# A change to a kernel

A Trainium2 kernel in Tile. Each change is traced through the code before it is run; then its result is given, and at the end why.

## The inputs

From the reference program:

~~~python
D_MODEL = 1024
BATCH = 1
SEQ = 1024
DEPTH = 1
MEM_LEN = 256
EPS = 1e-6
NEG_INF = -1e30
CONV_DIM = D_MODEL
CONV_KERNEL = 31
SSD_INNER = 2 * D_MODEL
SSD_HEAD_DIM = 64
SSD_HEADS = SSD_INNER // SSD_HEAD_DIM
SSD_GROUPS = 4
SSD_STATE = 128
SSD_CONV = 4
SSD_CHUNK = 128
SSD_XBC = SSD_INNER + 2 * SSD_GROUPS * SSD_STATE
ATTN_HEADS = 16
ATTN_KV_HEADS = 4
ATTN_HEAD_DIM = 64
ATTN_DIM = ATTN_HEADS * ATTN_HEAD_DIM
ATTN_KV_DIM = ATTN_KV_HEADS * ATTN_HEAD_DIM
ATTN_WINDOW = 128
ATTN_BLOCK = 128
REL_BUCKETS = 32
REL_MAX_DIST = 128
XATTN_HEADS = 4
XATTN_HEAD_DIM = D_MODEL // XATTN_HEADS
N_BRANCH = 3
MLP_HIDDEN = 4 * D_MODEL
OFF_CONV = 0
OFF_Z = OFF_CONV + 2 * CONV_DIM
OFF_XBC = OFF_Z + SSD_INNER
OFF_DT = OFF_XBC + SSD_XBC
OFF_Q = OFF_DT + SSD_HEADS
OFF_K = OFF_Q + ATTN_DIM
OFF_V = OFF_K + ATTN_KV_DIM
OFF_GATE = OFF_V + ATTN_KV_DIM
IN_COLS = OFF_GATE + N_BRANCH * D_MODEL
kernel_name = "hybrid_conv_ssd_swa_gated_trunk"
~~~

The reference program's inputs, by name, type and shape:

~~~text
x: float32 [1, 1024, 1024]
mem: float32 [1, 256, 1024]
rel_table: float32 [32, 16]
norm_mix: float32 [1, 1024]
w_in: float32 [1, 1024, 11808]
gate_bias: float32 [1, 3, 1024]
conv_dw_w: float32 [1, 31, 1024]
conv_dw_b: float32 [1, 1024]
conv_ln_g: float32 [1, 1024]
conv_ln_b: float32 [1, 1024]
w_conv_out: float32 [1, 1024, 1024]
ssd_conv_w: float32 [1, 4, 3072]
ssd_conv_b: float32 [1, 3072]
ssd_dt_bias: float32 [1, 32]
ssd_A_log: float32 [1, 32]
ssd_D: float32 [1, 32]
ssd_norm_g: float32 [1, 2048]
w_ssd_out: float32 [1, 2048, 1024]
attn_q_norm: float32 [1, 64]
attn_k_norm: float32 [1, 64]
attn_sinks: float32 [1, 16]
w_attn_out: float32 [1, 1024, 1024]
w_mix_out: float32 [1, 1024, 1024]
norm_xattn: float32 [1, 1024]
norm_mem: float32 [1, 1024]
w_xq: float32 [1, 1024, 1024]
w_xkv: float32 [1, 1024, 2048]
xattn_q_norm: float32 [1, 256]
xattn_k_norm: float32 [1, 256]
w_xo: float32 [1, 1024, 1024]
norm_mlp: float32 [1, 1024]
w_mlp_up: float32 [1, 1024, 4096]
w_mlp_down: float32 [1, 4096, 1024]
~~~

## The kernel

This version passes the check below. Parts that the changes do not touch are left out, as marked.

~~~python
import math
from contextlib import ExitStack
import numpy as np
import concourse.bass as bass
import concourse.tile as tile
from concourse import mybir
F32 = mybir.dt.float32
F32R = mybir.dt.float32r
AF = mybir.ActivationFunctionType
ALU = mybir.AluOpType
AX = mybir.AxisListType
PSUM = bass.MemoryType.PSUM
DRAM = bass.MemoryType.DRAM
P = 128
D = 1024
KT = D // P
T = 1024
NT = T // P
M = 256
EPS = 1e-6
NEG = -1e30
NTAP = 31
HPG = 8
# ... lines 24 to 42 left out
def trunk_kernel(tc, w_io):
# ... lines 44 to 46 left out
    with ctx:
        cpool = ctx.enter_context(tc.tile_pool(name="consts", bufs=1))
        wst = ctx.enter_context(tc.tile_pool(name="wstage", bufs=2))
        wp = ctx.enter_context(tc.tile_pool(name="wsplit", bufs=3))
        pg = ctx.enter_context(tc.tile_pool(name="pg", bufs=2, space=PSUM))
        pss = ctx.enter_context(tc.tile_pool(name="pss", bufs=4, space=PSUM))
        dram = ctx.enter_context(tc.tile_pool(name="scratch", bufs=1, space=DRAM))
        class Ordered:
            on = False
            def matmul(self, *a, **k):
                ins = nc.tensor.matmul(*a, **k)
                return tc.keep_in_program_order(ins) if self.on else ins
            def transpose(self, *a, **k):
                ins = nc.tensor.transpose(*a, **k)
# ... lines 61 to 66 left out
        def after(n, fn):
            side.append((steps_done[0] + n, fn))
        def step():
            steps_done[0] += 1
            owed[0] += pace[0]
            if owed[0] >= 1:
                owed[0] -= 1
                next(taps[0], 0)
            for i, (due, fn) in enumerate(side):
                if due <= steps_done[0]:
                    side.pop(i)
                    fn()
                    break
# ... lines 80 to 89 left out
        def C(name, i=0, n=1):
            o, w = _C[name]
            assert i + n <= w
            return cst[:, o + i:o + i + n]
# ... lines 94 to 107 left out
        d_h = dram.tile([8, P, T], F32, name="d_h")
# ... lines 109 to 111 left out
        def wslot(src, first=False, pool_=None, stage=None, tags=("wh", "wl")):
            with ExitStack() as e:
                if not first:
                    e.enter_context(tc.high_priority())
                st = (stage or wst).tile([P, 1024], F32, tag="ws", name="ws", bufs=2 if stage else None)
                if isinstance(src, list):
                    for n, part in enumerate(src):
                        nc.sync.dma_start(
                            st.rearrange("p (k n c) -> p k n c", k=2, n=2)[:, :, n, :],
                            part.rearrange("p (k c) -> p k c", c=256),
                        )
                else:
                    nc.sync.dma_start(st, src)
                wh = (pool_ or wp).tile([P, 1024], F32R, tag=tags[0], name="wh")
                wl = (pool_ or wp).tile([P, 1024], F32R, tag=tags[1], name="wl")
                act.copy(wh, st)
                pool.tensor_sub(wl, st, wh.bitcast(F32))
            return wh, wl
        def wpair(srcs, pool_):
            with tc.high_priority():
                wh = pool_.tile([P, 4, 512], F32R, tag="wh", name="wh2")
                wl = pool_.tile([P, 4, 512], F32R, tag="wl", name="wl2")
                for i, src in enumerate(srcs):
                    c = slice(i * 256, i * 256 + 256)
                    st = wst.tile([P, 1024], F32, tag="ws", name="ws")
# ... lines 137 to 141 left out
        def gemm_steps(slots, xh, xl, nk, pss_):
            for k in range(nk):
                wh, wl = slots(k)
                n = 0
                for stat, movs in ((wh, (xh, xl)), (wl, (xh,))):
                    for mv in movs:
                        for h in range(2):
                            sl = slice(h * 512, h * 512 + 512)
# ... lines 150 to 163 left out
        def ch_slots(src, first=False):
            wh, wl = wslot(src, first)
            return lambda k: (wh[:, k * P:(k + 1) * P], wl[:, k * P:(k + 1) * P])
        def gemm_tm(pss_, xh, xl, tts, slots, n):
            for k in range(KT):
                wh, wl = slots(k)
# ... lines 170 to 181 left out
        def tm_slots(src):
            pair = [wslot(src[i]) for i in range(2)]
            def at(k):
                wh, wl = pair[k // 4]
# ... lines 186 to 200 left out
        def token_rstd(pool_, acc, n, scale, eps, name):
            nt = n // P
            st = pss.tile([P, 512], F32, tag="s", name="ps_st")
            for t in range(nt):
                pe.matmul(st[:, t:t + 1], acc[:, t * P:(t + 1) * P], ones[:, 0:1], start=True, stop=True)
            return rsqrt_small(pool_, st[:, :nt], nt, scale, eps, name)
        def spread(pool_, r, n, name, out, dg=None):
            if dg is None:
                dg = pool_.tile([P, n], F32, tag=name + "_dg", name=name + "_dg")
            nt = n // P
            dve.tensor_mul(
                dg.rearrange("p (a b) -> p a b", b=P), ident.unsqueeze(1).to_broadcast([P, nt, P]),
                r.unsqueeze(2).to_broadcast([P, nt, P]),
            )
            for o in range(0, n, 512):
                po = pss.tile([P, 512], F32, tag="s", name="ps_bs")
                pe.matmul(po, ones, dg[:, o:o + 512], start=True, stop=True)
                act.copy(out[:, o:o + 512], po)
# ... lines 219 to 223 left out
        with ExitStack() as s1:
# ... lines 225 to 275 left out
            with ExitStack() as sc:
                xp = sc.enter_context(tc.tile_pool(name="xin", bufs=1))
                x2 = sc.enter_context(tc.tile_pool(name="xin2", bufs=2))
# ... lines 279 to 282 left out
                for k in range(KT):
# ... lines 284 to 293 left out
                    else:
                        sq = x2.tile([P, T], F32, tag="xsq", name="xsq")
# ... lines 296 to 303 left out
                for k in range(KT):
# ... lines 305 to 310 left out
                    else:
                        sq = x2.tile([P, M], F32, tag="msq", name="msq")
# ... lines 313 to 318 left out
                fps.append([pss.tile([P, 512], F32, tag="s", name="ps_s") for h in range(2)])
                for k in range(KT):
                    if k == KT - 1:
                        rx = token_rstd(xp, xacc, T, 1.0 / D, EPS, "xn")
                    for i in range(NRAW):
                        wh, wl = first[i](k)
                        for h in range(2):
                            sl = slice(h * 512, h * 512 + 512)
# ... lines 327 to 364 left out
                wk = sc.enter_context(tc.tile_pool(name="wkv", bufs=1))
                after(3, normalise)
                after(26, raw_gates)
                for s in range(4):
                    ps = pg.tile([P, T], F32, tag="g", name="ps_kv").rearrange("p (a b) -> p a b", b=512)
                    for kp in range(4):
                        wh, wl = wslot(
                            [w_io["w_xkv"][s * 2 + n, kp // 2][:, kp % 2 * 512:kp % 2 * 512 + 512] for n in range(2)],
                            pool_=wk if (s * 4 + kp) % 4 == 0 else None, stage=wk if kp % 2 else None,
# ... lines 374 to 419 left out
            taps[0] = convolve(taps_open.enter_context(tc.tile_pool(name="taps", bufs=1, side="right")))
            with ExitStack() as sc:
                w5 = sc.enter_context(tc.tile_pool(name="w512", bufs=3))
                tk = sc.enter_context(tc.tile_pool(name="tokens", bufs=2))
                def tm512(src, s, done):
                    ws = [wpair([src[s * 2 + i, h] for i in range(2)], w5) for h in range(2)]
                    for t2 in range(NT // 2):
                        ps = pg.tile([P, T], F32, tag="g", name="ps_tm").rearrange("p (a b) -> p a b", b=512)
                        for j in range(2):
                            tt = slice((t2 * 2 + j) * P, (t2 * 2 + j + 1) * P)
                            for k in range(KT):
                                wh, wl = (w[:, k % 4, :] for w in ws[k // 4])
                                pe.matmul(ps[:, j, :], uh[:, k, tt], wh, start=k == 0, stop=False)
                                pe.matmul(ps[:, j, :], uh[:, k, tt], wl, start=False, stop=False)
                                pe.matmul(ps[:, j, :], ul[:, k, tt], wh, start=False, stop=k == KT - 1)
                                if k % 2:
                                    step()
                        done(t2, ps)
                def heads_norm(tok, n):
                    sq = tk.tile([P, 2, n * 64], F32, tag="qsq", name="qsq", bufs=1)
                    act.activation(sq, tok, AF.Square)
                    ss = tk.tile([P, 2 * n], F32, tag=f"qss{n}", name="qss")
                    t4 = lambda ap: ap.rearrange("p a (h d) -> p (a h) d", d=64)
                    dve.tensor_reduce(ss, t4(sq), AX.X, ALU.add)
                    r = rsqrt_small(tk, ss, 2 * n, 1.0 / 64, EPS, f"qr{n}")
                    dve.tensor_mul(t4(tok), t4(tok), r.unsqueeze(2).to_broadcast([P, 2 * n, 64]))
                def to_channels(tok, n, dst, gcol, then):
# ... lines 447 to 457 left out
                    for j2 in range(n // 2):
                        after(TURN + j2, lambda j2=j2: piece(j2))
                def keys_values(t2, ps):
                    v = tk.tile([P, 2, 256], F32, tag="c4k", name="vtok")
                    act.copy(v, ps[:, :, 256:])
                    nc.sync.dma_start(d_v[t2 * 2:t2 * 2 + 2].rearrange("a p c -> p a c"), v)
# ... lines 464 to 467 left out
                    def dst():
                        kc.append(tk.tile([P, 2, 256], F32, tag="c4k", name="kch"))
                        return kc[0].rearrange("p j (a t) -> p j a t", a=2)
                    def store():
                        nc.sync.dma_start(d_k[:, :, t2 * 256:t2 * 256 + 256].rearrange("j p t -> p j t"), kc[0])
                    to_channels(tok, 2, dst, C("k_g"), store)
                qg8 = tk.tile([P, 1], F32, name="qg8", bufs=1)
                dve.tensor_scalar(qg8, C("q_g"), 0.125, None, ALU.mult)
                def queries_of(half):
                    def done(t2, ps):
# ... lines 478 to 481 left out
                        def dst():
                            if not qc:
                                qc.append(tk.tile([P, 2, 4, P], F32, tag="c4k", name="qch"))
                            return qc[0].rearrange("p a j t -> p j a t")
                        def store():
                            for a in range(2):
                                nc.sync.dma_start(d_q[t2 * 2 + a][:, half * 4:half * 4 + 4, :], qc[0][:, a, :, :])
                        to_channels(tok, 4, dst, qg8, store)
                    return done
                def z_of(g):
                    def done(t2, ps):
                        th = tk.tile([P, 2, 512], F32, tag="t4k", name="zth", bufs=3)
                        act.activation(th, ps, AF.Tanh, scale=0.5)
                        dve.scalar_tensor_tensor(th, th, 1.0, ps, ALU.add, ALU.mult)
                        nc.sync.dma_start(d_z[g * 4 + t2], th.rearrange("p a b -> p (a b)"))
# ... lines 497 to 501 left out
                nc.sync.dma_start(tb[:, 1, :], w_io["w_dt"])
# ... lines 503 to 506 left out
                def steps():
                    pdt = pg.tile([P, T], F32, tag="g", name="ps_dt")[:64]
                    for k in range(KT):
                        for mv in (UH, UL):
                            for h in range(2):
                                sl = slice(h * 512, h * 512 + 512)
                                pe.matmul(
                                    pdt[:, sl], tr[:, k, :], mv(k)[:, sl], start=k == 0 and mv is UH,
                                    stop=k == KT - 1 and mv is UL,
                                )
                        step()
                    dtT = tk.tile([P, T], F32, tag="t4k", name="dt_T", bufs=3)[:64]
                    act.copy(dtT, pdt)
                    after(4, lambda: softplus(dtT))
                def softplus(dtT):
# ... lines 522 to 531 left out
                    dve.tensor_add(v3, pd.rearrange("p (c h) -> p c h", h=32), row(C("dt_b", 0, 32)))
                    dve.tensor_scalar(z, v, -1.0, None, ALU.mult)
# ... lines 534 to 537 left out
                    dve.tensor_scalar(s, s, -1.0, None, ALU.mult)
# ... lines 539 to 544 left out
                    dve.tensor_scalar(z, q, 1.0 / (2 * NTERM + 1), 1.0 / (2 * NTERM - 1), ALU.mult, ALU.add)
# ... lines 546 to 550 left out
                    dve.scalar_tensor_tensor(dts, z, 2.0, v, ALU.mult, ALU.add)
                    aa = tb[:, 3, :32]
                    act.activation(aa, C("a_log", 0, 32), AF.Exp)
                    dve.scalar_tensor_tensor(
                        e.rearrange("p (c h) -> p c h", h=32), dts.rearrange("p (c h) -> p c h", h=32), -1.0,
                        row(aa), ALU.mult, ALU.mult,
                    )
                    after(32, sums)
                def sums():
# ... lines 560 to 563 left out
                    after(8, decays)
# ... lines 565 to 579 left out
                nc.sync.dma_start(rel, w_io["rel"])
# ... lines 581 to 591 left out
                after(8, distances)
                pace[0] = 0.6
                glu(1)
                tm512(w_io["w_kv"], 0, keys_values)
                glu(2)
                tm512(w_io["w_q"], 0, queries_of(0))
                glu(3)
                tm512(w_io["w_q"], 1, queries_of(1))
                glu(4)
                tm512(w_io["w_z"], 0, z_of(0))
                steps()
                glu(5)
                tm512(w_io["w_z"], 1, z_of(1))
                glu(6)
                tm512(w_io["w_z"], 2, z_of(2))
                glu(7)
                tm512(w_io["w_z"], 3, z_of(3))
                drain()
            with ExitStack() as sc:
                fs = sc.enter_context(ExitStack())
                ys = sc.enter_context(ExitStack())
                sp = ys.enter_context(tc.tile_pool(name="ssd", bufs=1, side="right"))
                fp = fs.enter_context(tc.tile_pool(name="fill", bufs=2))
# ... lines 615 to 621 left out
                def conv4(ct, out=None):
                    ps = gemm_ch(ch_slots(w_io["w_ch"][16 + ct]), UH, UL, KT, T)
# ... lines 624 to 626 left out
                    act.activation(a, v, AF.Identity, bias=C("c4_b", ct), scale=C("c4_w", ct * 4 + 3))
                    for s in range(1, 4):
                        dve.scalar_tensor_tensor(
                            a[:, s:], v[:, :T - s], C("c4_w", ct * 4 + 3 - s), a[:, s:], ALU.mult, ALU.add
# ... lines 631 to 633 left out
                    dve.scalar_tensor_tensor(out, v, 1.0, a, ALU.add, ALU.mult)
                    return out
                def to_tok(src, dst, behind=None):
# ... lines 637 to 641 left out
                    for o in range(2):
                        after(TURN_TOK + o, lambda o=o: piece(o))
                def cb_of(ctt, o):
                    pcb = pss.tile([P, 512], F32, tag="s", name="ps_cb")
                    for i in range(4):
                        tk = slice((o * 4 + i) * P, (o * 4 + i + 1) * P)
# ... lines 648 to 652 left out
                def core(g, ctt):
# ... lines 654 to 666 left out
                    def prepare(c):
                        hs = slice(c * 32 + g * HPG, c * 32 + (g + 1) * HPG)
# ... lines 669 to 671 left out
                        dve.tensor_mul(h3(xd), h3(xtok[:, c, :]), hb(dts[:, hs]))
                        xe = None
                        if c < NT - 1:
                            xe = fp.tile([P, GCOL], F32, tag="xe", name="xe")
                            pool.tensor_mul(h3(xe), h3(xtok[:, c, :]), hb(dtd[:, hs]))
                        pool.tensor_mul(h3(xtok[:, c, :]), h3(xtok[:, c, :]), hb(C("d_skip", g * HPG, HPG)))
# ... lines 678 to 683 left out
                def run(g, ctt, ops, exps, prepare):
# ... lines 685 to 687 left out
                    for c in range(NT):
                        fill(3)
                        hs = slice(c * 32 + g * HPG, c * 32 + (g + 1) * HPG)
# ... lines 691 to 693 left out
                        if c:
                            if c < NT - 1:
                                dec = fp.tile([P, GCOL], F32, tag="dec", name="dec", bufs=1)
                                pool.tensor_mul(h3(dec), h3(state), hb(cdec[:, hs]))
# ... lines 698 to 713 left out
                        if c:
                            yo = fp.tile([P, GCOL], F32, tag="yo", name="yo", bufs=1)
                            dve.tensor_mul(h3(yo), h3(pyo), hb(ecs[:, hs]))
# ... lines 717 to 721 left out
                def finish(g):
                    s1_ = sp.tile([P, NT], F32, tag="yss1", name="yss1")
                    for t2 in range(NT // 2):
                        zt = sp.tile([P, T], F32, tag="zt", name="zt", bufs=2).rearrange("p (a b) -> p a b", b=512)
                        nc.sync.dma_start(zt, d_z[g * 4 + t2].rearrange("p (a b) -> p a b", b=512))
                        y = xtok[:, t2 * 2:t2 * 2 + 2, :]
                        dve.tensor_mul(y, y, zt)
                        for j in range(2):
                            t = t2 * 2 + j
                            junk = sp.tile([P, GCOL], F32, tag="yjunk", name="yjunk")
                            act.activation(junk, y[:, j, :], AF.Square, accum_out=s1_[:, t:t + 1])
                    r = rsqrt_small(sp, s1_, NT, 1.0 / GCOL, 4 * EPS, "yr")
                    for tt in range(NT):
                        dve.tensor_scalar(xtok[:, tt, :], xtok[:, tt, :], r[:, tt:tt + 1], None, ALU.mult)
                    yts = {}
                    def piece(j, o):
# ... lines 738 to 741 left out
                        act.activation(yts[j][:, o * 512:(o + 1) * 512], ps, AF.Copy, scale=C("norm_g", g * 4 + j))
                        turned_y.append((g * 4 + j, o))
                        if o:
                            nc.sync.dma_start(d_yb[g * 4 + j], yts[j])
                    for j in range(4):
                        for o in range(2):
                            after(TURN_Y + j * (4 if g < 3 else 2) + o, lambda j=j, o=o: piece(j, o))
# ... lines 749 to 751 left out
                def turn_b(ctt):
                    to_tok(bt, btok)
                    for o in range(2):
                        after(TURN_TOK + o, lambda o=o: cb_of(ctt, o))
# ... lines 756 to 758 left out
                for g in range(4):
# ... lines 760 to 765 left out
                    for c in range(2):
                        after(2 + 4 * c, lambda c=c: do.exps(c))
# ... lines 768 to 778 left out
                ap_ = sc.enter_context(tc.tile_pool(name="attn", bufs=1))
                nsink = ap_.tile([P, 16], F32, name="nsink")
                dve.tensor_scalar(nsink, C("sinks", 0, 16), -1.0, None, ALU.mult)
# ... lines 782 to 803 left out
                at = sc.enter_context(tc.tile_pool(name="attn2", bufs=2))
                def scores(n, half):
# ... lines 806 to 811 left out
                    for p2 in range(2):
                        if p2:
                            yield
                        banks = [pss.tile([P, 512], F32, tag="s", name="ps_lg") for j in range(2)]
                        for q in range(2):
                            pr = p2 * 2 + q
                            for j in range(2):
                                kv = slice(j * 64, j * 64 + 64)
                                pe.matmul(
                                    banks[j][:, q * 256:q * 256 + kn], qn[n][kv, half * 4 + pr, :],
# ... lines 822 to 833 left out
                    sk = slice(half * 8, half * 8 + 8)
                    dve.scalar_tensor_tensor(nm, mx, -1.0, nsink[:, sk], ALU.mult, ALU.min)
# ... lines 836 to 848 left out
                    lgs.append(lg)
                    yield
                def turned(n, half, lg):
                    pTs = {}
                    pTl.append(pTs)
                    for b in range(1 if n == 0 else 0, 2):
                        for j in range(2):
                            pt = pss.tile([P, 512], F32, tag="s", name="ps_pt")
                            transposes(pt, [lg[:, pr * 2 + j, b * P:(b + 1) * P] for pr in range(4)])
                            pTs[b, j] = at.tile([P, 512], F32, tag="pT", name="pT", bufs=8)
                            act.copy(pTs[b, j], pt)
                        yield
# ... lines 861 to 877 left out
                for o in order[:2]:
                    for _ in scores(*o):
                        fill(1)
                fill(4)
                for i, o in enumerate(order):
                    pieces = [turned(*o, lgs[i]), scores(*order[i + 2]) if i + 2 < len(order) else iter(())]
                    for _ in range(2):
# ... lines 885 to 892 left out
        opa = ctx.enter_context(tc.tile_pool(name="opa", bufs=4))
        opb = ctx.enter_context(tc.tile_pool(name="opb", bufs=4))
        hp = ctx.enter_context(tc.tile_pool(name="h", bufs=1))
        ht = [hp.tile([P, T], F32, name=f"ht{i}") for i in range(KT)]
        def pair(pool_):
            return (
                pool_.tile([P, T], F32R, tag="oh", name="oh"), pool_.tile([P, T], F32R, tag="ol", name="ol"),
            )
        def split(pool_, src, scale=None):
            a, b = pair(pool_)
            if scale is None:
                act.copy(a, src)
                dve.tensor_sub(b, src, a.bitcast(F32))
            else:
                act.activation(a, src, AF.Copy, scale=scale)
                dve.scalar_tensor_tensor(b, src, scale, a.bitcast(F32), ALU.mult, ALU.subtract)
            return a, b
# ... lines 910 to 913 left out
        with ExitStack() as sc:
            mp = sc.enter_context(tc.tile_pool(name="merge", bufs=1))
            tp = sc.enter_context(tc.tile_pool(name="mtmp", bufs=2))
            merged = ht
            def load_split(srcs):
                out = []
                for k, s in enumerate(srcs):
                    if k % 3 < 2:
                        y = gp.tile([P, T], F32, tag="glu", name="yin")
                    else:
                        y = tp.tile([P, T], F32, tag="yin", name="yin", bufs=1)
                    nc.sync.dma_start(y, s)
                    out.append(split(opa if k < 4 else opb, y))
                return out
            def branch(parts, wsrc, gate0, first, between=None):
# ... lines 929 to 936 left out
                for i in range(KT):
# ... lines 938 to 943 left out
                    th = tp.tile([P, T], F32, tag="gth", name="gth")
                    nc.sync.dma_start(th, d_th[gate0 + i])
                    if first:
                        dve.scalar_tensor_tensor(merged[i], th, 1.0, ps, ALU.add, ALU.mult)
                    else:
                        dve.scalar_tensor_tensor(th, th, 1.0, ps, ALU.add, ALU.mult)
                        dve.tensor_add(merged[i], merged[i], th)
            branch(load_split([d_yb[i] for i in range(8)]), w_io["w_b0"], 8, True)
            yconv = mp.tile([P, KT, T], F32, name="yconv")
            acc = mp.tile([P, T], F32, name="ln_acc")
            for ct in range(8):
                nc.sync.dma_start(yconv[:, ct, :], d_cv[ct])
                if ct == 1:
                    pool.tensor_add(acc, yconv[:, 0, :], yconv[:, 1, :])
                elif ct > 1:
                    pool.tensor_add(acc, acc, yconv[:, ct, :])
            branch(load_split([d_yb[8 + i] for i in range(8)]), w_io["w_b1"], 8, False)
            onesd = mp.tile([P, P], F32, name="ones_d")
            dve.tensor_scalar(onesd, ones, 1.0 / D, None, ALU.mult)
            mean = mp.tile([P, T], F32, name="ln_mean")
            pr = mp.tile([P, T], F32, name="ln_r")
            def norm_step(i):
                if i == 1:
                    for h in range(2):
                        pm = pss.tile([P, 512], F32, tag="s", name="ps_mean")
                        pe.matmul(pm, onesd, acc[:, h * 512:h * 512 + 512], start=True, stop=True)
                        act.copy(mean[:, h * 512:h * 512 + 512], pm)
                    def centred(ct):
                        y = yconv[:, ct, :]
                        dve.tensor_sub(y, y, mean)
                        if ct == 0:
                            act.activation(acc, y, AF.Square)
                        else:
                            sq = tp.tile([P, T], F32, tag="lnsq", name="lnsq")
                            act.activation(sq, y, AF.Square)
                            pool.tensor_add(acc, acc, sq)
                    for ct in range(8):
                        after(2 + 3 * ct, lambda ct=ct: centred(ct))
                elif i == 5:
                    r = token_rstd(mp, acc, T, 1.0 / D, EPS, "ln")
                    after(4, lambda: spread(mp, r, T, "ln", pr, mean))
                    def scaled(ct):
                        y = yconv[:, ct, :]
                        dve.scalar_tensor_tensor(y, y, C("ln_g", ct), pr, ALU.mult, ALU.mult)
                        th = tp.tile([P, T], F32, tag="lnsq", name="lnth")
                        act.activation(th, y, AF.Tanh, bias=C("ln_b", ct), scale=0.5)
                        act.activation(y, y, AF.Identity, bias=C("ln_b", ct), scale=0.5)
                        dve.scalar_tensor_tensor(y, th, 1.0, y, ALU.add, ALU.mult)
                    for ct in range(8):
                        after(6 + 2 * ct, lambda ct=ct: scaled(ct))
            branch(load_split([d_yc[i] for i in range(8)]), w_io["w_c"], 16, False, norm_step)
            drain()
            parts = [split(opa if ct < 4 else opb, yconv[:, ct, :]) for ct in range(8)]
            branch(parts, w_io["w_a"], 0, False)
        gs.close()
        opc = ctx.enter_context(tc.tile_pool(name="opc", bufs=4))
        xr = ctx.enter_context(tc.tile_pool(name="xr", bufs=1))
        with tc.tile_pool(name="mix", bufs=2) as tp:
            parts = [split(opa if i < 4 else opb, ht[i], 0.5) for i in range(KT)]
            u2 = []
            acc = xr.tile([P, T], F32, tag="acc", name="h_acc")
            def squares(i):
                if i == 0:
                    act.activation(acc, ht[i], AF.Square)
                else:
                    sq = tp.tile([P, T], F32, tag="sq", name="h_sq")
                    act.activation(sq, ht[i], AF.Square)
                    pool.tensor_add(acc, acc, sq)
            for i in range(KT):
                ps = gemm_ch(ch_slots(w_io["w_mix"][i]), hi(parts), lo(parts), KT, T)
                xin = tp.tile([P, T], F32, tag="xin", name="xin")
                nc.sync.dma_start(xin, w_io["xT"][i])
                dve.tensor_add(ht[i], xin, ps)
                if i < 4:
                    u2.append(split(opc, ht[i], C("g_x", i)))
                squares(i)
            for i in range(4, KT):
                u2.append(split(opa, ht[i], C("g_x", i)))
        with ExitStack() as sc:
            qp = sc.enter_context(tc.tile_pool(name="xq", bufs=1))
            q2 = sc.enter_context(tc.tile_pool(name="xq2", bufs=2))
            rx, rx2 = [], []
            def factors():
                rx.append(token_rstd(xr, acc, T, 1.0 / D, EPS, "hx"))
                rx2.append(xr.tile([P, NT], F32, name="rx2"))
                dve.tensor_mul(rx2[0], rx[0], rx[0])
            after(2, factors)
            xg = qp.tile([P, 2], F32, name="xg")
            dve.tensor_scalar(xg, C("xq_g", 0, 2), 1.0 / 16, None, ALU.mult)
            def queries(h, inner=False):
                slots = tm_slots(w_io["w_xq"][h])
                qT = q2.tile([P, 2, T], F32, tag="xqT", name="xqT")
                if h == 0:
                    quads = [pg.tile([P, T], F32, tag="g", name="ps_tm").rearrange("p (a b) -> p a b", b=256) for o in range(2)]
                    for t0 in range(2):
                        tts = range(t0, NT, 2)
                        gemm_tm([quads[t // 4][:, t % 4, :] for t in tts], hi(u2), lo(u2), tts, slots, 256)
                for o in range(2):
                    ps = tm_quad(hi(u2), lo(u2), o, slots) if h else quads[o]
# ... lines 1043 to 1045 left out
                    for i in range(4):
                        junk = qp.tile([P, 256], F32, tag="xjunk", name="xjunk")
                        act.activation(junk, tok[:, i, :], AF.Square, accum_out=ss[:, i:i + 1])
                    rx_ = slice(o * 4, o * 4 + 4)
                    dve.tensor_mul(ss, ss, rx2[0][:, rx_])
                    r = rsqrt_small(q2, ss, 4, 1.0 / 256, EPS, "xr")
                    dve.tensor_mul(r, r, rx[0][:, rx_])
# ... lines 1053 to 1057 left out
                    for d in range(2):
                        after(TURN_XQ + d, lambda d=d, turn=turn: turn(d))
                return qT
            def attend(h, qT, outs, start):
# ... lines 1062 to 1069 left out
                def scores(t2):
                    ps = pss.tile([P, 512], F32, tag="s", name="ps_xl")
                    for j in range(2):
                        tt = t2 * 2 + j
# ... lines 1074 to 1078 left out
                    pr2 = slice(t2 * 2, t2 * 2 + 2)
# ... lines 1080 to 1083 left out
                    pps[t2] = pp
                    for j in range(2):
                        tt = t2 * 2 + j
# ... lines 1087 to 1092 left out
                def turn(t2):
                    if t2 % 2 == 0:
                        pTs[t2 // 2] = qp.tile([P, 2, 512], F32, tag="xpT", name="xpT")
                    pp = pps.pop(t2)
                    pt = pss.tile([P, 512], F32, tag="s", name="ps_xpt")
                    transposes(pt, [pp[:, j, b * P:(b + 1) * P] for b in range(2) for j in range(2)])
                    q_ = (t2 % 2) * 256
                    act.copy(pTs[t2 // 2][:, :, q_:q_ + 256], pt.rearrange("p (a b) -> p a b", b=256))
                def values(o, d):
                    po = pss.tile([P, 512], F32, tag="s", name="ps_xo")
                    for b in range(2):
                        pe.matmul(po, xv[:, b, d * P:d * P + P], pTs[o][:, b, :], start=b == 0, stop=b == 1)
                    a, b_ = outs[d]
                    sl = slice(o * 512, o * 512 + 512)
                    act.copy(a[:, sl], po)
                    dve.tensor_sub(b_[:, sl], po, a[:, sl].bitcast(F32))
                for at, fn, args in (
                    (0, scores, (0,)), (2, scores, (1,)), (5, turn, (0,)), (6, scores, (2,)), (7, turn, (1,)),
                    (8, scores, (3,)), (10, values, (0, 0)), (11, values, (0, 1)), (12, turn, (2,)), (13, turn, (3,)),
                    (15, values, (1, 0)), (16, values, (1, 1)),
                ):
                    after(start + at, lambda fn=fn, args=args: fn(*args))
            def project(parts, slot, i2, j):
                wh, wl = last_slot[0] = slot
                cols = lambda w, k: w[:, k * 256 + j * P:k * 256 + j * P + P]
                ps = gemm_ch(lambda k: (cols(wh, k), cols(wl, k)), hi(parts), lo(parts), 4, T)
                hv = ht[i2 * 2 + j]
                dve.tensor_add(hv, hv, ps)
            last_slot = [None]
            parts0 = [pair(opb) for _ in range(4)]
            qT = queries(0)
            qT1 = queries(1)
            attend(0, qT, parts0[:2], 0)
            qT = queries(2)
            attend(1, qT1, parts0[2:], 1)
            qT3 = queries(3)
            parts1 = [pair(opa) for _ in range(4)]
            attend(2, qT, parts1[:2], 2)
            attend(3, qT3, parts1[2:], 15)
            for i2 in range(4):
                project(parts0, wslot(w_io["w_xo"][0, i2]), i2, 0)
                project(parts0, last_slot[0], i2, 1)
            drain()
        def spare():
            for pool_, tags, n in ((opc, ("oh", "ol"), 4), (opb, ("oh", "ol"), 4), (opd, ("sl",), 3)):
                for tag in tags:
                    for _ in range(n):
                        yield pool_, tag
            for i in (0, 4, 1, 5, 2, 6, 3, 7):
                yield hp, f"ht{i}"
            yield opd, "sl"
        opd = ctx.enter_context(tc.tile_pool(name="opd", bufs=4))
        spares = spare()
        blocks = {}
        def slice_of(name, src):
            pool_, tag = next(spares)
            t = pool_.tile([P, 2, 512], F32R, tag=tag, name="blk")
# ... lines 1150 to 1196 stand in the diff
            dve.tensor_mul(q, q, q)
            rb = xr.tile([P, T], F32, tag="acc", name="rb")
            dg = opa.tile([P, T], F32, tag="ol", name="f_dg")
            f.append(rb)
# ... lines 1201 to 1207 stand in the diff
                nstat[0] += 1
                if n < 6:
                    t = wp.tile([P, 2, 512], F32R, tag=("wh", "wl")[n % 2], name="st")
                else:
                    t = opa.tile([P, 2, 512], F32R, tag="oh", name="st")
# ... lines 1213 to 1220 stand in the diff
                    for q in range(2):
                        w = (wst if q else mp).tile([P, 1024], F32, tag="ws", name="ws", bufs=2)
                        nc.sync.dma_start(w, w_io["w_up"][pr * 2 + q])
                        ws.append(w)
                    a11, a12, a21, a22 = ws[0][:, :512], ws[0][:, 512:], ws[1][:, :512], ws[1][:, 512:]
                    s1, s2, s3 = (mp.tile([P, 512], F32, tag="s", name="s", bufs=3) for _ in range(3))
                    dve.tensor_add(s1, a21, a22)
                    dve.tensor_sub(s2, s1, a11)
                    dve.tensor_sub(s3, a11, a21)
                    st = {}
                    srcs = {1: a11, 2: a12, 4: a22, 5: s1, 6: s2, 7: s3}
                    for j in order:
                        if j == 3:
                            dve.tensor_sub(s2, a12, s2)
                            st[j] = stationary(s2)
                        else:
                            st[j] = stationary(srcs[j])
                banks = {}
                names = {1: "x11", 2: "x21", 3: "x22", 4: "t4", 5: "t1", 6: "t2", 7: "t3"}
                ra, rb_ = (opa.tile([P, T], F32, tag="ol", name="r") for _ in range(2))
                p1 = mp.tile([P, 512], F32, tag="p1", name="p1", bufs=2)
                u2 = mp.tile([P, 512], F32, tag="u2", name="u2")
                u5 = mp.tile([P, 512], F32, tag="u5", name="u5")
                seen = set()
                def square(o):
                    dve.scalar_tensor_tensor(o, o, 0.0, o, ALU.max, ALU.mult)
                for j in order:
                    ps = banks[j] = pss.tile([P, 512], F32, tag="s", name="ps_up")
                    for k in range(4):
                        x = blocks[names[j]][k]
                        wh, wl = (st[j][:, h, k * P:(k + 1) * P] for h in range(2))
                        pe.matmul(ps, wh, x[:, 0, :], start=k == 0, stop=False)
                        pe.matmul(ps, wh, x[:, 1, :], start=False, stop=False)
                        pe.matmul(ps, wl, x[:, 0, :], start=False, stop=k == 3)
                        if k % 2:
                            step()
                    seen.add(j)
                    if j == 1:
                        act.copy(p1, ps)
                    if j in (1, 6) and {1, 6} <= seen:
                        dve.tensor_add(u2, p1, banks[6])
                    if j in (5, 6) and {5, 6} <= seen:
                        dve.tensor_add(u5, u2, banks[5])
                    if j == 7:
                        dve.tensor_add(u2, u2, ps)
                        o = rb_[:, 512:]
                        dve.tensor_add(o, u2, banks[5])
                        square(o)
                    if j == 2:
                        o = ra[:, :512]
                        dve.tensor_add(o, p1, ps)
                        square(o)
                    if j == 3:
                        o = ra[:, 512:]
                        dve.tensor_add(o, u5, ps)
                        square(o)
                        nc.sync.dma_start(d_r[pr * 2], ra)
                    if j == 4:
                        o = rb_[:, :512]
                        dve.tensor_add(o, u2, ps)
# ... lines 1281 to 1288 stand in the diff
                    if q < 2:
                        ps = pg.tile([P, T], F32, tag="g", name="ps_d")
                        outs.append([ps[:, :512], ps[:, 512:]])
                    else:
                        outs.append([pss.tile([P, 512], F32, tag="s", name="ps_d2") for h in range(2)])
                hs = []
                for blk in range(8):
                    slots = []
                    for i2 in range(2):
                        if blk % 2:
# ... lines 1299 to 1332 stand in the diff
def _tm(w):
    n = w.shape[1]
    return np.ascontiguousarray(w.reshape(2, 4, P, n // 256, 256).transpose(3, 0, 2, 1, 4)).reshape(n // 256, 2, P, 1024)
def _kb(w):
    k, n = w.shape
    return np.ascontiguousarray(w.reshape(k // 512, 4, P, n // 256, 256).transpose(0, 3, 2, 1, 4)).reshape(k // 512, n // 256, P, 1024)
def _cols(v):
    return np.ascontiguousarray(v.reshape(-1, P).T)
def _rows(v):
    return np.ascontiguousarray(np.broadcast_to(v.reshape(1, -1), (P, v.size)))
def _matrices():
    m = np.zeros((P, NMAT), np.float32)
    m[:, IDENT:IDENT + P] = np.eye(P)
    m[:, TRI:TRI + P] = np.triu(np.ones((P, P)))
    m[127, SEL:SEL + P] = 1
    m[:, ONES:ONES + P] = 1
    for i in range(P):
        dist = 127 - i
        if dist < 16:
            b = dist
        else:
            b = 16 + int(np.float32(np.log(np.float32(dist) / np.float32(16))) / np.float32(math.log(8.0)) * np.float32(16))
            b = min(b, 31)
        m[b, HOT + i] = 1
    return m
def pack(inputs):
    g = {k: np.asarray(v) for k, v in inputs.items()}
    w_in = g["w_in"][0]
    heads = lambda w, order: w.reshape(D, -1, 64)[:, order].reshape(D, -1)
    q = heads(w_in[:, 7200:8224], HEAD_ORDER)
    wc = g["w_attn_out"][0].reshape(16, 64, D)[HEAD_ORDER].reshape(D, D)
# ... lines 1364 to 1377 left out
    return {
# ... lines 1379 to 1389 left out
        "w_b0": _ch(g["w_ssd_out"][0][:D]),
        "w_b1": _ch(g["w_ssd_out"][0][D:]),
# ... lines 1392 to 1395 left out
        "w_xo": _kb(g["w_xo"][0]),
# ... lines 1397 to 1399 left out
def build(nc, packed):
    io = {k: nc.dram_tensor(k, v.shape, mybir.dt.from_np(v.dtype), kind="ExternalInput").ap() for k, v in packed.items()}
    io["outT"] = nc.dram_tensor("outT", (KT, P, T), F32, kind="ExternalOutput").ap()
    with tile.TileContext(nc) as tc:
        trunk_kernel(tc, io)
def kernel(**inputs):
# ... lines 1406 to 1411 left out
    out = r.results[0]["outT"]
    return np.ascontiguousarray(out.reshape(D, T).T).reshape(1, T, D)
~~~

## The check

Each version is built for the chip and then run in the instruction-level simulator with its race detector on. The run must end, and the outputs must be finite and agree with the reference within bounds. A version can fail by a data race, a semaphore race, a deadlock, NaN or inf, wrong values, a read of memory that it has not written, or a refusal by the build. The simulator fills memory that was never written with NaN and refuses most reads of bytes that still belong to an earlier tile. Tile gives a tile its slot at its first write; tiles of one tag take their slots in the order in which the code first writes them, while other ready work may be reordered; a deadlock over slots is found when the kernel is built.

## Change 1, to the kernel above

~~~diff
--- before.py
+++ after.py
@@ -1150,47 +1150,9 @@
             act.copy(t[:, 0, :], src)
             dve.tensor_sub(t[:, 1, :], src, t[:, 0, :].bitcast(F32))
             blocks.setdefault(name, []).append(t)
-        acc = xr.tile([P, T], F32, tag="acc", name="h_acc3")
-        with tc.tile_pool(name="pre", bufs=2) as tp:
-            rbx = opd.tile([P, T], F32, tag="sl", name="rbx")
-            dg = tp.tile([P, T], F32, tag="sq", name="hx_dg", bufs=1)
-            after(0, lambda: spread(xr, rx[0], T, "hx", rbx, dg))
-            for kp in range(4):
-                if kp % 2 == 0:
-                    slots = [wslot(w_io["w_xo"][1, kp // 2 + 2 * q]) for q in range(2)]
-                vs = []
-                for q in range(2):
-                    i = kp + 4 * q
-                    project(parts1, slots[q], i // 2, kp % 2)
-                    nc.sync.dma_start(d_h[i], ht[i])
-                    v = tp.tile([P, T], F32, tag="v", name="v")
-                    dve.scalar_tensor_tensor(v, ht[i], C("g_mlp", i), rbx, ALU.mult, ALU.mult)
-                    vs.append(v)
-                    if i == 0:
-                        act.activation(acc, ht[i], AF.Square)
-                    else:
-                        sq = tp.tile([P, T], F32, tag="sq", name="sq", bufs=1)
-                        act.activation(sq, ht[i], AF.Square)
-                        pool.tensor_add(acc, acc, sq)
-                    lo_, hi_ = v[:, :512], v[:, 512:]
-                    if q == 0:
-                        slice_of("x11", lo_)
-                        t1 = tp.tile([P, 512], F32, tag="t1", name="t1", bufs=1)
-                        dve.tensor_sub(t1, hi_, lo_)
-                        slice_of("t1", t1)
-                t2, t3 = (tp.tile([P, 512], F32, tag="t", name="t") for _ in range(2))
-                b12, (b21, b22) = vs[0][:, 512:], (vs[1][:, :512], vs[1][:, 512:])
-                dve.tensor_sub(t2, b22, t1)
-                slice_of("t2", t2)
-                slice_of("x21", b21)
-                slice_of("x22", b22)
-                dve.tensor_sub(t3, b22, b12)
-                slice_of("t3", t3)
-                dve.tensor_sub(t2, b21, t2)
-                slice_of("t4", t2)
         f = []
         def factor():
-            r = token_rstd(xr, acc, T, 1.0 / D, EPS, "hm")
+            r = token_rstd(xr, sums[0], T, 1.0 / D, EPS, "hm")
             q = xr.tile([P, NT], F32, name="rq")
             dve.reciprocal(q, rx[0])
             dve.tensor_mul(q, q, r)
@@ -1201,7 +1163,37 @@
             after(4, lambda: spread(xr, q, T, "f", rb, dg))
         with ExitStack() as sc:
             mp = sc.enter_context(tc.tile_pool(name="up", bufs=1))
-            after(8, factor)
+            rbx = opd.tile([P, T], F32, tag="sl", name="rbx")
+            dg = opd.tile([P, T], F32, tag="sl", name="hx_dg")
+            after(0, lambda: spread(xr, rx[0], T, "hx", rbx, dg))
+            for kp in range(4):
+                if kp % 2 == 0:
+                    slots = [wslot(w_io["w_xo"][1, kp // 2 + 2 * q]) for q in range(2)]
+                vs = []
+                for q in range(2):
+                    i = kp + 4 * q
+                    project(parts1, slots[q], i // 2, kp % 2)
+                    nc.sync.dma_start(d_h[i], ht[i])
+                    v = opd.tile([P, T], F32, tag="sl", name="v")
+                    dve.scalar_tensor_tensor(v, ht[i], C("g_mlp", i), rbx, ALU.mult, ALU.mult)
+                    vs.append(v)
+                    lo_, hi_ = v[:, :512], v[:, 512:]
+                    if q == 0:
+                        slice_of("x11", lo_)
+                        t1 = mp.tile([P, 512], F32, tag="p1", name="t1", bufs=2)
+                        dve.tensor_sub(t1, hi_, lo_)
+                        slice_of("t1", t1)
+                t2 = mp.tile([P, 512], F32, tag="u2", name="t2")
+                t3 = mp.tile([P, 512], F32, tag="u5", name="t3")
+                b12, (b21, b22) = vs[0][:, 512:], (vs[1][:, :512], vs[1][:, 512:])
+                dve.tensor_sub(t2, b22, t1)
+                slice_of("t2", t2)
+                slice_of("x21", b21)
+                slice_of("x22", b22)
+                dve.tensor_sub(t3, b22, b12)
+                slice_of("t3", t3)
+                dve.tensor_sub(t2, b21, t2)
+                slice_of("t4", t2)
             nstat = [0]
             def stationary(src):
                 n = nstat[0] % 10
@@ -1213,8 +1205,23 @@
                 act.copy(t[:, 0, :], src)
                 pool.tensor_sub(t[:, 1, :], src, t[:, 0, :].bitcast(F32))
                 return t
+            def squares_of(i):
+                if i == 0:
+                    sums.append(xr.tile([P, T], F32, tag="acc", name="h_acc3"))
+                hq = opa.tile([P, T], F32, tag="ol", name="h_sq3")
+                nc.sync.dma_start(hq, d_h[i])
+                if i == 0:
+                    act.activation(sums[0], hq, AF.Square)
+                else:
+                    act.activation(hq, hq, AF.Square)
+                    pool.tensor_add(sums[0], sums[0], hq)
+            sums = []
             ORDER = (6, 1, 5, 7, 2, 3, 4)
             for pr in range(16):
+                if 2 <= pr < 10:
+                    squares_of(pr - 2)
+                elif pr == 11:
+                    after(0, factor)
                 order = ORDER if pr else (1, 5, 6, 2, 3, 7, 4)
                 with tc.high_priority():
                     ws = []
@@ -1281,8 +1288,7 @@
                         square(o)
                         nc.sync.dma_start(d_r[pr * 2 + 1], rb_)
             drain()
-        with ExitStack() as sc:
-            dp = sc.enter_context(tc.tile_pool(name="down", bufs=2))
+        if True:
             for hf in range(2):
                 outs = []
                 for q in range(4):
@@ -1299,34 +1305,43 @@
                             slots.append(wslot(w_io["w_down"][blk, hf * 2 + i2], pool_=opa, tags=("oh", "ol")))
                         else:
                             slots.append(wslot(w_io["w_down"][blk, hf * 2 + i2]))
-                    for k in range(4):
-                        n = blk * 4 + k
+                    ins = []
+                    def operand(n):
                         r = opc.tile([P, T], F32, tag="ol", name="r_in")
                         nc.sync.dma_start(r, d_r[n])
                         if 20 <= n < 24:
                             hs.append(opd.tile([P, T], F32, tag="sl", name="hv"))
                             nc.sync.dma_start(hs[-1], d_h[hf * 4 + n - 20])
-                        xh, xl = split(opb, r)
-                        for q in range(4):
-                            wh, wl = (w[:, k * 256 + q % 2 * P:k * 256 + q % 2 * P + P] for w in slots[q // 2])
-                            for h in range(2):
-                                sl = slice(h * 512, h * 512 + 512)
-                                pe.matmul(outs[q][h], wh, xh[:, sl], start=n == 0, stop=False)
-                                pe.matmul(outs[q][h], wh, xl[:, sl], start=False, stop=False)
-                                pe.matmul(outs[q][h], wl, xh[:, sl], start=False, stop=n == 31)
+                        ins.append(split(opb, r))
+                    def product(k, q, h):
+                        n = blk * 4 + k
+                        xh, xl = ins[k]
+                        wh, wl = (w[:, k * 256 + q % 2 * P:k * 256 + q % 2 * P + P] for w in slots[q // 2])
+                        sl = slice(h * 512, h * 512 + 512)
+                        pe.matmul(outs[q][h], wh, xh[:, sl], start=n == 0, stop=False)
+                        pe.matmul(outs[q][h], wh, xl[:, sl], start=False, stop=False)
+                        pe.matmul(outs[q][h], wl, xh[:, sl], start=False, stop=n == 31)
+                    if blk < 7:
+                        for k in range(4):
+                            operand(blk * 4 + k)
+                            for q in range(4):
+                                for h in range(2):
+                                    product(k, q, h)
+                                step()
+                        continue
+                    for k in range(4):
+                        operand(28 + k)
+                    for q in range(4):
+                        i = hf * 4 + q
+                        o = hp.tile([P, T], F32, tag=f"ht{i}", name="o")
+                        for h in range(2):
+                            sl = slice(h * 512, h * 512 + 512)
+                            for k in range(4):
+                                product(k, q, h)
                             step()
-                            if n == 31:
-                                i = hf * 4 + q
-                                o = dp.tile([P, T], F32, tag="o", name="o")
-                                for h in range(2):
-                                    sl = slice(h * 512, h * 512 + 512)
-                                    dve.tensor_mul(o[:, sl], outs[q][h], f[0][:, sl])
-                                    if hf:
-                                        dve.tensor_add(o[:, sl], o[:, sl], hs[q][:, sl])
-                                        nc.sync.dma_start(w_io["outT"][i][:, sl], o[:, sl])
-                                if not hf:
-                                    pool.tensor_add(o, o, hs[q])
-                                    nc.sync.dma_start(w_io["outT"][i], o)
+                            dve.tensor_mul(o[:, sl], outs[q][h], f[0][:, sl])
+                            dve.tensor_add(o[:, sl], o[:, sl], hs[q][:, sl])
+                            nc.sync.dma_start(w_io["outT"][i][:, sl], o[:, sl])
 def _ch(w):
     k, n = w.shape
     return np.ascontiguousarray(w.reshape(k // P, P, n // P, P).transpose(2, 1, 0, 3)).reshape(n // P, P, k)
~~~

### Trace

1. The diff, hunk by hunk.
 - Pool `pre` goes, with its tags `sq`, `v`, `t1`, `t`; the loop `for kp in range(4)` leaves it, and so do the inline squares into `acc`.
 - `factor` now reads `sums[0]` instead of `acc`.
 - The `kp` loop returns inside pool `up`. `rbx`, `dg` and `v` all use `opd` tag `sl`; `t1`, `t2`, `t3` use `mp` tags `p1` (2), `u2` (1), `u5` (1).
 - `squares_of(i)` reloads `d_h[i]` into `opa` tag `ol` and accumulates into `sums[0]` (`xr` tag `acc`) for pr 2 to 9; `after(0, factor)` is placed at pr 11.
 - Pool `down` goes.
 - The down loop is split into `operand` and `product`; block 7 runs per output q, h; `o` takes `hp` tag `ht{i}`.

2. Names. `sums` was earlier a function in the same outer scope, `def sums()`, passed by value at `after(32, sums)` and long since run before `sums = []`. `factor` is called from pr 11 on, when `sums[0]` exists (appended at pr 2). `rbx` and `dg` are written by `spread`, queued by `after(0, ...)`. Does the write come in the code before `v` reads `rbx`? The body of `gemm_ch` is left out, but `project` runs through it, and the same queue entry served the same first `v` before. The `sl` sequence is therefore `dg` (written first in `spread`), `rbx`, then the `v` tiles.

3. Spare order, since blocks also draw on `sl`. `spare()` yields `opc` oh x4, ol x4 (indices 0 to 7), `opb` oh x4, ol x4 (8 to 15), `opd` sl x3 (16 to 18), then ht0, 4, 1, 5, 2, 6, 3, 7 (19 to 26), then `opd` sl (27). That is 28, matching 7 names by 4 `kp`. Each `kp` draws in the order x11, t1, t2, x21, x22, t3, t4.
 - kp 0 draws 0 to 6, kp 1 draws 7 to 13, kp 2 draws 14 to 20, kp 3 draws 21 to 27.
 - So in kp 2: x11 = 14 and t1 = 15 (`opb`), t2 = 16, x21 = 17, x22 = 18 (all `opd` sl), t3 = 19 (ht0), t4 = 20 (ht4).
 - The ht spares: ht0 and ht4 had their last reads in kp 0; at kp 3 index 25 takes ht3, whose store and `v` read precede it. These close.

4. The `sl` slots by hand. `opd = ctx.enter_context(tc.tile_pool(name="opd", bufs=4))`, four slots.
 - Start: `dg`, `rbx` take two. `dg` is free after the two `pe.matmul(po, ones, dg[...])`. `rbx` is read by every `dve.scalar_tensor_tensor(v, ht[i], C("g_mlp", i), rbx, ...)`, the last for i = 7 in kp 3.
 - kp 0: v0, v4. Live: `rbx`, v0, v4, one slot free. v0 is last read by `dve.tensor_sub(t3, b22, b12)`, v4 by `dve.tensor_sub(t2, b21, t2)`. The blocks are in `opc`.
 - kp 1: v1, v5 take the free slot and one released by kp 0. Blocks are in `opc` and `opb`. No trouble.
 - kp 2: v2, v6. Live: `rbx`, v2, v6; one slot free.

5. kp 2, the draws from `sl`. `slice_of("t2", t2)` writes block 16: four slots in use, `rbx`, v2, v6, block 16. `slice_of("x21", b21)` needs block 17. Can a slot come free without it? v2 still has `dve.tensor_sub(t3, b22, b12)` to come, which stands later in the code but depends on neither block 17 nor 18: it reads v6 and v2 and writes `u5`. Other ready work may be reordered, so it can go ahead and release v2. Block 17 then takes that slot, and the question moves to block 18.

6. `slice_of("x22", b22)` does `act.copy(t[:, 0, :], src)` and `dve.tensor_sub(t[:, 1, :], src, ...)` with `src` = the upper half of v6. Holders of the four slots: `rbx`, v6, block 16, block 17.
 - Block 16 and block 17 are read by `x = blocks[names[j]][k]` in the matmuls of every `pr`, through pr 15, and pr 0's products also need all four k of a name, kp 3's blocks among them. No release before kp 3.
 - v6 cannot be released: the very copy into block 18 reads it.
 - `rbx` is released after v3 and v7 are computed from it. v3 and v7 are `sl` tiles whose first writes come after block 18 in the code, and tiles of one tag are first written in that order. They wait behind block 18.
 So block 18 waits for `rbx` or v6, and both wait for block 18.

7. Does any reordering escape? Liveness at block 18's first write needs `rbx`, v6, 16, 17, 18 at once: five tiles on four slots. Tag order forbids v3 and v7 from going first. The former version held only `rbx` and three blocks in `sl` at this point (its `v` lived in `pre`), which is four, and block 27 took `rbx`'s slot after v7. The constant 4 agrees with that, and the new `v` makes the fifth. Could the first block drawn from `sl` be a different index? `opc` and `opb` each give 4 + 4, and nothing in the printed lines draws `next(spares)` apart from `slice_of`, so 16 stands.

8. Remaining places. `t1` in `p1` (2) and `t2`, `t3` in `u2`, `u5` (1 each): each kp's reads precede the next first write, and `p1`, `u2`, `u5` of the pr loop follow with the same [P, 512] F32 shape. No cycle there.
 - `squares_of`: `hq` joins the `ol` rotation of `opa` (4) beside `ra`, `rb_`; each use ends with a `pool.tensor_add` or a store, so slots come back. The first trip writes `sums[0]` by the Square directly, before any add. GpSimd touches only SBUF here.
 - `rb` takes tag `acc` after `token_rstd` has read `sums[0]`; `q` depends on that result, so the order is by data.
 - Down loop: for blk 0 to 6 each (q, h) sees k in order, and blk 7 keeps k inside, with `start` at n == 0 and `stop` at n == 31. Each bank holds one group. `opb` holds four pairs, exactly block 7's need.
 - `hs`: four `sl` tiles per `hf`, appended at n 20 to 23 and read at blk 7; they fit four slots.
 - The final `dve.tensor_mul` reads one PSUM operand and one SBUF operand, which the Trainium skill's PSUM page allows: at most one tensor input from PSUM.

9. Weighing. The slot cycle of steps 5 to 7 does not depend on timing; it holds on every schedule and is met while slots are given out, before anything executes. Nothing else found competes with it. The forecast is a deadlock over the slots of tag `sl` in `opd`, found at the build, at block 18 (x22 of kp 2).

Verdict before the run: it deadlocks (chance of passing: 3 in 100).

### Result

The version deadlocked.

~~~text
DeadlockException: Deadlock detected!
Tile blk_14842 (needed by I-14843, InstTensorCopy from kernel.py::1150) is waiting for a slot of tag 'sl' of pool 'opd' (bufs=4); all of that tag's slots are held by blk_14836, blk_14839, rbx_14562, v_14831.
Tile ws_15373 (needed by I-15374, InstDMACopy from kernel.py::1230) is waiting for a slot of tag 'ws' (without tag= or offset=, a tile's tag is its name) of pool 'up' (bufs=2); all of that tag's slots are held by ws_15081, ws_15227.
Tile st_15103 (needed by I-15104, InstTensorCopy from kernel.py::1205) is waiting for a slot of tag 'wl' of pool 'wsplit' (bufs=3); all of that tag's slots are held by st_14952, st_14958, st_14965.
Tile ws_15375 (needed by I-15376, InstDMACopy from kernel.py::1230) is waiting for a slot of tag 'ws' (without tag= or offset=, a tile's tag is its name) of pool 'wstage' (bufs=2); all of that tag's slots are held by ws_15083, ws_15229.
Tile st_15100 (needed by I-15101, InstTensorCopy from kernel.py::1205) is waiting for a slot of tag 'wh' of pool 'wsplit' (bufs=3); all of that tag's slots are held by st_14949, st_14955, st_14962.
Tile st_15243 (needed by I-15244, InstTensorCopy from kernel.py::1205) is waiting for a slot of tag 'oh' of pool 'opa' (bufs=4); all of that tag's slots are held by st_14968, st_15091, st_15094, st_15097.
Tile s_15232 (needed by I-15235, InstTensorTensor from kernel.py::1235) is waiting for a slot of tag 's' (without tag= or offset=, a tile's tag is its name) of pool 'up' (bufs=3); all of that tag's slots are held by s_15086, s_15087, s_15231.
If the tiles on a line above must be live at the same time, raise bufs= for their tag or give some of them another tag.
  line 1425, in kernel: build(nc, packed)
  line 1418, in build: with tile.TileContext(nc) as tc:
~~~

## Trying a fix

Steps 4 to 6 found it: blk_14842 is block 18, and blk_14836, blk_14839, rbx_14562, v_14831 are blocks 16, 17, rbx and v6. Returning v to a two-slot tag outside `sl` cures it; `ws` of `mp` has that shape and adds no bytes.

~~~diff
--- before.py
+++ after.py
@@ -1175,5 +1175,5 @@
                     project(parts1, slots[q], i // 2, kp % 2)
                     nc.sync.dma_start(d_h[i], ht[i])
-                    v = opd.tile([P, T], F32, tag="sl", name="v")
+                    v = mp.tile([P, T], F32, tag="ws", name="v", bufs=2)
                     dve.scalar_tensor_tensor(v, ht[i], C("g_mlp", i), rbx, ALU.mult, ALU.mult)
                     vs.append(v)
~~~

After `dg` is released, `sl` holds rbx and blocks 16, 17, 18: four on four. Block 27 takes rbx's slot after v7. Each kp has two v tiles in `ws`, released by that kp's slices and subtractions; the w_up tiles follow them in code order. No pool grows. The other message lines look like waits of pr 0 and pr 1 behind the missing blocks. The moved squares and the late factor remain untried beyond the build. Chance of passing: 86 in 100.

The patched version passed the check.

The run confirms that moving `v` out of `sl` removes the deadlock, and shows no second fault in the later code; the patched version was not run on a chip. The patch cures the fault and keeps the change. Of the w_up tiles only the `q` = 0 ones share `ws` of `mp` with `v`; those of `q` = 1 are in `wst`. The try's words on the other message lines are not right: the seven `st` holders from st_14949 to st_14968 are those of `pr` 0, so by the numbering st_15100 and st_15103 wait in `pr` 1, st_15243 and s_15232 in `pr` 2, and ws_15373 and ws_15375 in `pr` 3. They do stand behind the missing blocks, since the products of `pr` 0 cannot finish without them. Given up is some room to load the first `q` = 0 tiles early, since they wait for `v` slots. Another place to mend is `spare()`, whose `sl` draws could come later.

## Why change 1 failed

The deciding rule is the stated first-write order of a tag: a tile waiting for a slot also holds back every later tile of that tag, and with it the last reads those later tiles would make. The four slots are printed at `opd`. Before the change, `v` had its own tag with `bufs=2` in `pre`, so `sl` never had to carry the source of a slice beside its blocks.

On a chip. The build stops while the instructions are being ordered, so no program exists and nothing reaches a chip.

The trace in hindsight. The forecast was right. Steps 5 to 7 decided it, and the message bears them out. The `v` it names is the second of `kp` 2: block 18 is copied from its upper half, `b22`, so that tile must still hold a slot, and the message lists only one `v`. One clause of step 8 is false but harmless: not every use of `opa` tag `ol` ends with a `pool.tensor_add` or a store, since the first `hq` is last read by `act.activation(sums[0], hq, AF.Square)` and `f_dg` by the matmuls of `spread`; those slots come back as well. Step 2 rested in part on the left-out body of `gemm_ch`. The doubt of step 5, whether x21 finds a slot, is settled: it holds one. Step 8 named no second fault, and the patched version passes with the moved squares, the late `factor` and the new down loop as the change wrote them.

To carry over. When temporaries move into a tag that long-lived tiles also draw from, walk the draws in first-write order and count at each one the tiles still to be read, including the source being copied and any tile that later draws of the same tag must still read.
